# A change to a kernel

A Trainium2 kernel in raw Bass. Each change is traced through the code before it is run; then its result is given, and at the end why.

## The inputs

From the reference program:

~~~python
D_MODEL = 1024
BATCH = 1
SEQ = 256
DEPTH = 1
N_MEM = 256
SSD_EXPAND = 2
D_INNER = SSD_EXPAND * D_MODEL
SSD_HEAD_DIM = 64
SSD_HEADS = D_INNER // SSD_HEAD_DIM
SSD_GROUPS = 4
SSD_STATE = 128
CONV_WIDTH = 4
SSD_CHUNK = 128
XBC_DIM = D_INNER + 2 * SSD_GROUPS * SSD_STATE
MLA_HEADS = 16
QK_NOPE_DIM = 64
QK_ROPE_DIM = 32
QK_HEAD_DIM = QK_NOPE_DIM + QK_ROPE_DIM
V_HEAD_DIM = 64
Q_LORA_RANK = 384
KV_LORA_RANK = 256
ROPE_THETA = 10000.0
Q_BLOCK = 128
XA_HEADS = 4
XA_HEAD_DIM = D_MODEL // XA_HEADS
N_EXPERT_GROUPS = 4
EXPERTS_PER_GROUP = 8
N_EXPERTS = N_EXPERT_GROUPS * EXPERTS_PER_GROUP
TOP_K = 2
D_EXPERT = 256
RMS_EPS = 1e-6
IN_SPLITS = (D_INNER, XBC_DIM, SSD_HEADS, Q_LORA_RANK, KV_LORA_RANK, QK_ROPE_DIM, D_MODEL, D_MODEL)
IN_PROJ_DIM = D_INNER + XBC_DIM + SSD_HEADS + Q_LORA_RANK + KV_LORA_RANK + QK_ROPE_DIM + 2 * D_MODEL
PLE_DIM = 256
MIX_WIDTH = D_MODEL
HG_WIDTH = D_MODEL // 2
HG_HEADS = 4
HG_DK = HG_WIDTH // HG_HEADS
HG_CHUNK = 64
def setup_inputs(seed=0):
    out = dict(first_inputs(seed))
    for name, value in second_inputs(seed + 1).items():
        if name != "x":
            out[name + "_2"] = value
    return out
def setup_inputs(seed=0):
    import zlib
    import numpy as np
    out = dict(_drawn_inputs(seed))
    spreads = {}
    factors = {'ssd_norm': 3.183,
     'q_a_norm': 8.0,
     'kv_a_norm': 4.364,
     'norm_xattn': 5.792,
     'norm_mem': 3.575,
     'b_router_group': 22.523,
     'b_router_expert': 25.839,
     'hg_out_norm_2': 2.814,
     'norm_moe': 6.75,
     'sb_out_norm_2': 2.807}
    for name, (base, spread) in spreads.items():
        noise = np.random.default_rng([zlib.crc32(name.encode()), seed]).standard_normal(out[name].shape)
        drawn = base * np.exp(spread * noise) if base else spread * noise
        out[name] = jnp.asarray(drawn.astype(out[name].dtype))
    for name, factor in factors.items():
        out[name] = (out[name] * factor).astype(out[name].dtype)
    return out
~~~

## The kernel

This version passes the check below. Parts that the changes do not touch are left out, as marked.

~~~python
import numpy as np
import concourse.bass as bass
from concourse import mybir
F32 = mybir.dt.float32
F32R = mybir.dt.float32r
I32 = mybir.dt.int32
U8 = mybir.dt.uint8
ALU = mybir.AluOpType
ACT = mybir.ActivationFunctionType
AX = mybir.AxisListType
KB = 1024
NEG = -1.0e30
EPS = 1e-6
NRAW = 4
PIECE = 2048
CAP = 32
LOGEXP, SILU, SIGM = "natural_log_exp_and_others", "silu_and_others", "sigmoid_and_others"
class Marks:
    def __init__(self, nc):
        self.nc, self.sems, self.count, self.value = nc, {}, {}, {}
# ... lines 21 to 24 left out
    def did(self, name, *label, by=1):
        self.count[name] = self.count.get(name, 0) + by
        if label:
            self.value[label] = name, self.count[name]
        return self.sem(name), by
    def at(self, *label):
# ... lines 31 to 38 left out
        self.e, self.done = e, {}
    def wait_ge(self, sem, n):
        if sem is None:
            assert isinstance(self.e, Idle), n
            return
        key = sem.name
        if self.done.get(key, 0) < n:
            self.done[key] = n
            self.e.wait_ge(sem, n)
class Idle:
# ... lines 49 to 55 left out
    def If(self, cond):
        return self
# ... lines 58 to 61 left out
class Banks:
    def __init__(self, marks, tiles, name):
        self.marks, self.tiles, self.name = marks, tiles, name
        self.turn, self.uses, self.of = {}, {}, {}
    def reset(self):
        self.turn, self.uses = {}, {}
    def take(self, *use, among=(0, 1, 2, 3, 4, 5, 6, 7)):
        i = self.turn.get(among, 0)
        self.turn[among] = i + 1
        b = among[i % len(among)]
        n = self.uses.get(b, 0)
        self.uses[b] = n + 1
        self.of[use] = b
        self.marks.value["emptied", *use] = f"{self.name}{b}", n + 1
        return self.tiles[b], (self.marks.sem(f"{self.name}{b}"), n)
    def ps(self, *use):
        return self.tiles[self.of[use]]
    def emptied(self, *use):
        return self.marks.did(f"{self.name}{self.of[use]}")
def constants():
    p = np.arange(128)
    ident = np.eye(128, dtype=np.float32)
# ... lines 84 to 99 left out
    masks = np.zeros((128, 7, 128), np.float32)
    for i in range(7):
        L = 2 << i
# ... lines 103 to 109 stand in the diff
           "norm_final", "attn_pre_norm_2", "hg_out_norm_2", "sb_out_norm_2", "attn_post_norm_2", "ffn_pre_norm_2",
           "ffn_post_norm_2", "hg_lower_gamma_2")
# ... lines 112 to 169 left out
def build(nc, I, out, parts, vectors):
    at = [(nc.sbuf_base + 63) // 64 * 64]
    def sb(name, shape, dt, offset=None):
        n = 1 if dt == U8 else 4
        for s in shape[1:]:
            n *= s
        if offset is None:
            offset = at[0]
            at[0] += (n + 63) // 64 * 64
        return nc.alloc_sbuf_tensor_at(name, shape, dt, offset=offset)
# ... lines 180 to 183 left out
    lb, flag = sb("lb", [128, 32], F32), sb("flag", [128, 4], I32)
    xu_at = at[0]
    XUh, XUl = sb("XUh", [128, 8, 256], F32R), sb("XUl", [128, 8, 256], F32R)
# ... lines 187 to 192 stand in the diff
    rs_at = at[0]
    rs, ru = sb("rs", [128, 512], F32), sb("ru", [128, 256], F32)
    cs_at = at[0]
# ... lines 196 to 201 left out
    def R(name, shape, dt, offset):
        if name not in made:
            n = 4
            for s in shape[1:]:
                n *= s
            assert offset + n <= size, (name, offset + n, size)
            made[name] = sb(name, shape, dt, rbase + offset)
        return made[name]
# ... lines 210 to 216 stand in the diff
    dtb, alog, epsc, nea = small[:, 0:1], small[:, 1:2], small[:, 2:3], small[:, 3:4]
    dsk, brt, rcol, rcol8, rmoe = small[:, 4:20], small[:, 20:56], small[:, 56:58], small[:, 58:60], small[:, 60:62]
# ... lines 219 to 223 left out
    first = {name: p[0] for name, p in place.items()}
    moe0, moe1 = first["e_gate"], first["hz"]
    expert = {(n, e): i for n in ("gate", "up", "down") for e, i in enumerate(place["e_" + n])}
    ffn = {(n, c): i for n in ("gate", "up", "down") for c, i in enumerate(place["f_" + n])}
# ... lines 228 to 236 stand in the diff
        spare["whi", j] = sb(f"xhi{j}", [128, PIECE], F32, spare_at + j * 8 * KB)
# ... lines 238 to 244 stand in the diff
    def turn_of(i):
        return i if i < moe0 else i - moe1 + moe0
# ... lines 247 to 260 left out
    def plain_of(i):
        return raw_of(i).rearrange("p (a b) -> p a b", a=pieces[i][1])
    col, vec_at, nvec = {}, {}, 0
    for name, n in vectors.items():
        vec_at[name] = nvec
        col[name] = vec[:, nvec:nvec + n]
# ... lines 267 to 301 left out
    wr, lg = R("wr", [128, 8, 36], F32, 16 * KB), R("lg", [128, 2, 40], F32, 16 * KB + 1152)
    rt, rk = R("rt", [128, 256], F32, 16 * KB + 1536), R("rk", [128, 2, 64], F32, 18 * KB + 512)
# ... lines 304 to 321 stand in the diff
    sq, sk = R("sq", [128, 4, 256], F32, 16 * KB), R("sk", [128, 4, 256], F32, 20 * KB)
    sv = R("sv", [128, 2, 512], F32, 24 * KB)
# ... lines 324 to 348 left out
    def halves(ps, a=2):
        return ps[:, :].rearrange("p (a n) -> p a n", a=a)
    def pe_program(pe):
        w = Once(pe)
        def triple(ps, h, l, xh, xl, kt, ready=None, start=True, stop=True, loose=False):
# ... lines 354 to 372 left out
        def chunk_tok(name, c, xh, xl, kt, ready, banks=bank):
# ... lines 374 to 412 left out
        ps, free = bank.take("dt")
# ... lines 414 to 418 left out
        ps, free = bank.take("ckv_kpe")
# ... lines 420 to 425 left out
        ps, free = bank.take("dtk")
# ... lines 427 to 655 left out
        lg_ps, free = bank.take("lg")
# ... lines 657 to 666 left out
        ps, free = bank.take("n_moe", "ms")
# ... lines 668 to 674 left out
        for q in range(2):
            for j in range(2):
# ... lines 677 to 680 left out
                t.then_inc(*did("route_pe", "xtok", j, q))
        ps, free = bank.take("count")
        w.wait_ge(*free)
        w.wait_ge(*at_("route", "sel"))
# ... lines 685 to 687 left out
        ps, free = bank.take("rank")
        w.wait_ge(*free)
        pe.matmul(ps[:, 0:32], strict[:, :], sel[:, 0, :])
        pe.matmul(ps[:, 32:64], ones[:, :], sel[:, 0, :], start=True, stop=False)
        pe.matmul(ps[:, 32:64], strict[:, :], sel[:, 1, :], start=False, stop=True).then_inc(*did("route_pe", "rank_ps"))
# ... lines 693 to 708 stand in the diff
        chunk("hz", 1, XUh, XUl, 8, split_ready("n_pre2"), banks=ebank)
# ... lines 710 to 717 left out
        ps, free = ebank.take("rcol")
# ... lines 719 to 831 left out
        ps, free = ebank.take("n_post1", "ms")
# ... lines 833 to 861 left out
        ps, free = ebank.take("n_ffn", "ms", among=(0, 1, 2, 3))
# ... lines 863 to 873 left out
        def ple_proj(q):
# ... lines 875 to 881 left out
            else:
                t.then_inc(*did("w_used", "used", i))
        ple_proj(0)
        ple_proj(1)
        ps, free = ebank.take("n_post2", "ms", among=(4, 5, 6, 7))
        w.wait_ge(*free)
        row_sum("n_post2", ps[:, 0:256], T8).then_inc(*did("norm_pe", "n_post2", "ms"))
# ... lines 889 to 903 left out
        t.then_inc(*did("w_used", "used", i))
    routed = [("lg",), ("n_moe", "ms"), ("count",), ("rank",)] + [("xtok", j, q) for j in range(2) for q in range(2)]
    def pe_dense(pe, w):
        for use in routed:
            w.wait_ge(*at_("emptied", *use))
        ps, free = dbank.take("combT", among=(0, 1, 2, 3))
        w.wait_ge(*free)
        w.wait_ge(*at_("route", "comb"))
        for j in range(2):
            t = pe.transpose(ps[:, 128 * j:128 * j + 128], comb[:, j, :], ident)
        t.then_inc(*did("dense_pe", "dense", "combT"))
        ps, free = dbank.take("rrow", among=(0, 1, 2, 3))
        w.wait_ge(*free)
        for j in range(2):
            t = pe.matmul(ps[:, 128 * j:128 * j + 128], rmoe[:, j:j + 1].broadcast_to([128, 128]), ident)
        t.then_inc(*did("dense_pe", "dense", "rrow"))
        w.wait_ge(*at_("emptied", "combT"))
        w.wait_ge(*at_("emptied", "rrow"))
        yb = [dbank.take("dy", j, among=(4 + j,)) for j in range(4)]
        for _, free in yb:
            w.wait_ge(*free)
        def up(n, e):
            i = expert[n, e]
            x = plain_of(i)
            ps, free = dbank.take("dup", n, e, among=(0, 1, 2, 3))
            w.wait_ge(*free)
# ... lines 930 to 936 stand in the diff
            x = plain_of(i)
            w.wait_ge(*at_("loaded", i))
            w.wait_ge(*at_("dense", "scaled", e))
            for d in range(8):
# ... lines 941 to 948 stand in the diff
            for e in range(4 * g, 4 * g + 4):
                up("up", e)
                ps, free = dbank.take("cbt", e, among=(0, 1, 2, 3))
                w.wait_ge(*free)
                pe.matmul(ps[:, 0:256], ident[0:32, e:e + 1].broadcast_to([32, 128]), combT[0:32, :]).then_inc(*did("dense_pe", "cbt", e))
            for e in range(4 * g, 4 * g + 4):
                down(e)
    def pe_sparse(pe, w):
# ... lines 957 to 963 stand in the diff
                w.wait_ge(*free)
# ... lines 965 to 977 stand in the diff
            w.wait_ge(*free)
            for j in range(2):
                t = pe.transpose(ps[:, 128 * j:128 * j + 128], comb[:, j, :], ident)
            t.then_inc(*did("moe_pe", "moe", "combT"))
        def spread_positions():
            ps, free = sbank.take("posrow", among=(5,))
            w.wait_ge(*free)
            w.wait_ge(*at_("moe", "combT_out"))
            for k in range(2):
# ... lines 987 to 993 stand in the diff
                for e in range(4 * g, 4 * g + 4):
                    w.wait_ge(*at_("loaded", expert[name, e]))
                for k in range(8):
# ... lines 997 to 1003 stand in the diff
        def turn(g):
            ps, free = sbank.take("turn", g, among=(2, 3))
# ... lines 1006 to 1015 stand in the diff
                w.wait_ge(*free)
                dps.append(ps)
            w.wait_ge(*at_("emptied", "turn", g))
            for e in range(4 * g, 4 * g + 4):
                w.wait_ge(*at_("loaded", expert["down", e]))
            for f in range(2):
                for k in range(2):
# ... lines 1023 to 1029 stand in the diff
            for _, free in yb:
                w.wait_ge(*free)
            w.wait_ge(*at_("moe", "pt", g))
            w.wait_ge(*at_("emptied", "down", g, 0))
            w.wait_ge(*at_("emptied", "down", g, 1))
# ... lines 1035 to 1043 stand in the diff
        for g in range(8):
            up(g)
            if g == 0:
                spread_positions()
                yb = [sbank.take("sy", j, among=(4 + j,)) for j in range(4)]
            if g < 7:
# ... lines 1050 to 1058 stand in the diff
        def table(name):
            if state["table"] != name:
                state["table"] = name
                act.preload_act_table_set(name)
        def copy(out, in_, **kw):
            return act.activation(out, in_, ACT.Copy, **kw)
        def ahead(last, stop):
            while state["split"] <= last and state["split"] < stop:
# ... lines 1067 to 1070 left out
                w.wait_ge(*at_("loaded", i))
# ... lines 1072 to 1076 left out
                copy(h[:, 0:n], r).then_inc(*did("w_hi", "hi", i))
        def upcoming(name, c, stop=moe0):
            ahead(first[name] + c + 2, stop)
        def norm(nm, src, nt, D, gain, src_at, free_at, ng=1, hs=None, banks=bank):
# ... lines 1081 to 1085 left out
            act.activation(T8[:, 0:m, :], src[:, 0:m, :], ACT.Square).then_inc(*did("norm_act", nm, "sq" if n % 2 == 0 else "squares"))
# ... lines 1087 to 1108 left out
        def root(nm, r, banks, D=1024):
# ... lines 1110 to 1161 left out
        turn = 0
# ... lines 1163 to 1324 left out
        for mj in range(2):
            for r in range(2):
                w.wait_ge(*at_("xa_pT", mj, r))
                copy(PXT[mj][:, 2 * r:2 * r + 2, :], halves(bank.ps("xpT", mj, r))).then_inc(*bank.emptied("xpT", mj, r))
        for hd in range(4):
            w.wait_ge(*at_("xa_o", hd))
            copy(OXh[:, 2 * hd:2 * hd + 2, :], halves(bank.ps("xo_h", hd))).then_inc(*did("xa_act", "xa", "oh", hd))
        for c in range(4):
            upcoming("xo", c)
            w.wait_ge(*at_("n_xattn", "lo", 1))
            w.wait_ge(*at_("emptied", "xo", c))
# ... lines 1336 to 1347 left out
        for q in range(2):
            for j in range(2):
                w.wait_ge(*at_("xtok", j, q))
                copy(XT[:, j, 512 * q:512 * q + 512], bank.ps("xtok", j, q)[:, :], scale=rmoe[:, j:j + 1]).then_inc(*bank.emptied("xtok", j, q))
        w.wait_ge(*at_("route", "e_in"))
        e4 = rt[:, 32:40].rearrange("p (j n) -> p j n", j=2)
        act.activation(e4, e4, ACT.Exp).then_inc(*did("route_act", "route", "e"))
        w.wait_ge(*at_("route", "dl"))
# ... lines 1356 to 1369 stand in the diff
        for c in range(4):
            w.wait_ge(*at_("moe", "added", c))
# ... lines 1372 to 1383 left out
        ps = ebank.ps("n_pre2", "ms")
# ... lines 1385 to 1501 left out
        def ffn_act(c):
# ... lines 1503 to 1509 left out
            if c > 1:
                w.wait_ge(*at_("used", ffn["down", c - 2]))
            copy(fah[s][:, :, :], fhs[s][:, :, :]).then_inc(*did("ffn_act", "ffn", "hi", c))
# ... lines 1513 to 1524 left out
        for q in range(4):
            w.wait_ge(*(at_("ple_proj", q) if q < 3 else at_("used", first["ple_proj"])))
            copy(pp[:, 2 * q:2 * q + 2, :], halves(ebank.ps("ple_proj", q))).then_inc(*ebank.emptied("ple_proj", q))
        for c in range(4):
            w.wait_ge(*at_("post2", c))
            copy(XUh[:, 2 * c:2 * c + 2, :], H[:, 2 * c:2 * c + 2, :]).then_inc(*did("hx_act", "hx", "hi", c))
# ... lines 1531 to 1534 left out
        for j in range(2):
            w.wait_ge(*(at_("ple_last", 0) if j == 0 else at_("used", first["ple_gate"] + 3)))
            act.activation(pg[:, 6 + j, :], ebank.ps("ple_last", j)[:, 0:256], ACT.Sigmoid).then_inc(*ebank.emptied("ple_last", j))
    def act_dense(act, w, table):
        w.wait_ge(*at_("dense", "combT"))
        act.activation(combT[:, :], dbank.ps("combT")[:, 0:256], ACT.Copy).then_inc(*dbank.emptied("combT"))
        table(SILU)
        for e in range(32):
# ... lines 1543 to 1557 stand in the diff
                t = copy(wsl[c, g:g + 1], sbank.ps("gw", g)[c, e:e + 1])
            t.then_inc(*sbank.emptied("gw", g))
        gather(0)
        w.wait_ge(*at_("moe", "combT"))
        copy(combT[:, :], sbank.ps("combT")[:, 0:256]).then_inc(*sbank.emptied("combT"))
        marks.value["moe", "combT_out"] = marks.value["emptied", "combT"]
# ... lines 1564 to 1584 stand in the diff
            copy(Y[:, 0:512], sbank.ps("down", g, 0)[:, :]).then_inc(*sbank.emptied("down", g, 0))
    def dve_program(dve):
# ... lines 1587 to 1602 left out
        def norm(nm, src, nt, D, gain, dst, src_at, free_at, ng=1, hl=None):
# ... lines 1604 to 1608 left out
            if m2 < n:
                dve.tensor_tensor(T8[:, m2:n, :], src[:, m2:n, :], src[:, m2:n, :], ALU.mult).then_inc(*did("norm_dve", nm, "sq2"))
# ... lines 1611 to 1732 left out
        turn = 0
# ... lines 1734 to 1948 left out
                dve.tensor_tensor(T8b[:, 6:8, :], H[:, 6:8, :], col["norm_moe"][:, 6:8].unsqueeze(2).broadcast_to([128, 2, 256]),
                                  ALU.mult).then_inc(*did("norm_dve", "n_moe", "x", 3))
# ... lines 1951 to 1968 left out
        gm, gs, gw, m1, m2, dl, w1, w2_ = (pair(i) for i in range(8))
# ... lines 1970 to 1988 left out
        dve.tensor_tensor(dl, m2, m1, ALU.subtract).then_inc(*did("route_dve", "route", "dl"))
        first_of(ohs[:, :, 1, :], ea, m2, 32, s32)
        dve.tensor_tensor(sel[:, :, :], ohs[:, :, 0, :], ohs[:, :, 1, :], ALU.add).then_inc(*did("route_dve", "route", "sel"))
        dve.tensor_scalar(rk[:, 0, 32:40], iota[:, 0:8], -4.0 * CAP, None, ALU.mult).then_inc(*did("route_dve", "route", "below"))
        w.wait_ge(*at_("route", "e"))
        r_(dve.tensor_reduce(gs, e4, AX.X, ALU.add))
        w.wait_ge(*at_("count_ps"))
        dve.tensor_reduce(rt[:, 253:254], bank.ps("count")[:, 0:32], AX.X, ALU.max).then_inc(*bank.emptied("count"))
        w.wait_ge(*at_("emptied", "count"))
        dve.tensor_copy(flag[:, 0:1], rt[:, 253:254]).then_inc(*did("route_dve", "route", "flag"))
        dve.reciprocal(gw, gs).then_inc(*did("route_dve"))
        w.wait_ge(*at_("rank_ps"))
        ps = bank.ps("rank")
# ... lines 2002 to 2006 left out
        w.wait_ge(*at_("dma", "slots"))
        for j in range(2):
# ... lines 2009 to 2015 stand in the diff
        r_(dve.tensor_scalar(m1, w2_, 1.0, None, ALU.add))
# ... lines 2017 to 2021 left out
        dve.tensor_tensor(comb[:, :, 0:32], comb[:, :, 0:32], place2[:, :, 0, :], ALU.add).then_inc(*did("route_dve", "route", "comb"))
        dve.tensor_tensor(pgrp[:, :, :, :], comb[:, :, 32:34].unsqueeze(1).broadcast_to([128, 8, 2, 2]),
                          rk[:, 0, 32:40].unsqueeze(2).unsqueeze(3).broadcast_to([128, 8, 2, 2]), ALU.add).then_inc(*did("route_dve", "route", "free"))
        w.wait_ge(*at_("route", "flag"))
        most = dve.value_load(flag[0:1, 0:1])
        held_, counted = dict(w.done), dict(marks.count)
# ... lines 2028 to 2039 stand in the diff
            f = slice(4 * i, 4 * i + 4)
            for c in (2 * i, 2 * i + 1):
                w.wait_ge(*at_("moe", "added", c))
            dve.tensor_tensor(T8[:, f, :], H[:, f, :], H[:, f, :], ALU.mult).then_inc(*did("norm_dve", "n_final", "sq"))
# ... lines 2044 to 2047 left out
        dve.tensor_tensor(T8[:, 0:4, :], T8[:, 0:4, :], T8[:, 4:8, :], ALU.add).then_inc(*did("norm_dve"))
        w.wait_ge(*now("norm_dve"))
        dve.tensor_tensor(T8[:, 0:2, :], T8[:, 0:2, :], T8[:, 2:4, :], ALU.add).then_inc(*did("norm_dve", "n_final", "acc"))
# ... lines 2051 to 2271 left out
        for c in range(4):
            w.wait_ge(*(at_("ffn_y", c) if c < 3 else at_("used", ffn["down", 10])))
            dve.tensor_tensor(ff[:, 2 * c:2 * c + 2, :], halves(ebank.ps("ff", c)), ru2, ALU.mult).then_inc(*ebank.emptied("ff", c))
# ... lines 2275 to 2282 left out
        for c in range(4):
            f = slice(2 * c, 2 * c + 2)
            w.wait_ge(*at_("hx", "hi", c))
            rest(XUl[:, f, :], H[:, f, :], XUh[:, f, :]).then_inc(*did("ffn_dve", "hx", "lo", c))
        ahead(first["ple_gate"] + 2, end)
        def last(f, c):
            dve.tensor_tensor(pg[:, f, :], pg[:, f, :], pp[:, f, :], ALU.mult).then_inc(*did("ffn_dve"))
            w.wait_ge(*now("ffn_dve"))
            dve.tensor_tensor(H[:, f, :], H[:, f, :], pg[:, f, :], ALU.add).then_inc(*did("ffn_dve", "ple", "h", c))
# ... lines 2292 to 2296 left out
                ahead(first["ple_gate"] + 3, end)
        w.wait_ge(*at_("emptied", "ple_proj", 3))
# ... lines 2299 to 2313 stand in the diff
            w.wait_ge(*at_("used", expert["up", e]))
            dve.tensor_tensor(x, x, halves(dbank.ps("dup", "up", e)), ALU.mult).then_inc(*dbank.emptied("dup", "up", e))
            w.wait_ge(*at_("emptied", "dup", "up", e))
            w.wait_ge(*at_("cbt", e))
# ... lines 2318 to 2359 stand in the diff
        w.wait_ge(*at_("used", first["ssd_out"] + 7))
        w.wait_ge(*at_("n_ckv", "lo", 0))
# ... lines 2362 to 2369 left out
        pool.dma_start(wr[:, :, :], I["c_router"].rearrange("p (k n) -> p k n", k=8)).then_inc(*did("router", "dma", "router", by=16))
        w.wait_ge(*at_("xa_pT", 1, 1))
        pool.dma_start(slots[:, :], I["c_slots"]).then_inc(*did("slots", "dma", "slots", by=16))
        w.wait_ge(*at_("moe", "added", 3))
# ... lines 2374 to 2376 left out
    def sp_program(sp):
# ... lines 2378 to 2384 left out
        sp.dma_start(H[:, :, :], I["c_x"].rearrange("p (k n) -> p k n", k=8)).then_inc(*did("x", "dma", "x", by=16))
        for i in range(len(pieces)):
            load(i)
        for c in range(3):
            w.wait_ge(*at_("ple", "h", c))
            sp.dma_start(out[:, 512 * c:512 * c + 512].rearrange("p (k n) -> p k n", k=2), H[:, 2 * c:2 * c + 2, :]).then_inc(*did("out", by=16))
        for j in range(2):
            w.wait_ge(*at_("ple", "h", 3 + j))
            sp.dma_start(out[:, 1536 + 256 * j:1792 + 256 * j], H[:, 6 + j, :]).then_inc(*did("out", "dma", "out", by=16))
        w.wait_ge(*at_("dma", "out"))
    for program in (pe_program, act_program, dve_program, pool_program, sp_program):
# ... lines 2396 to 2402 stand in the diff
        def _(e):
            pe_program(e)
# ... lines 2405 to 2438 left out
~~~

## The check

Each version is built for the chip and then run in the instruction-level simulator with its race detector on. The run must end, and the outputs must be finite and agree with the reference within bounds. A version can fail by a data race, a semaphore race, a deadlock, NaN or inf, wrong values, a read of memory that it has not written, or a refusal by the build. The simulator fills memory that was never written with NaN and refuses most reads of bytes that still belong to an earlier tile.

## Change 1, to the kernel above

~~~diff
--- before.py
+++ after.py
@@ -103,7 +103,7 @@
         same = (p[:, None] // L) == (p[None, :] // L)
         masks[:, i, :] = same & ((p[:, None] % L) < L // 2) & ((p[None, :] % L) >= L // 2)
     reset = np.tile((np.arange(1024) % 64 != 0).astype(np.float32)[None, :], (128, 1))
-    slots = np.concatenate([np.tile(np.arange(256, dtype=np.float32)[None, :], (128, 1)),
+    slots = np.concatenate([np.tile(np.arange(128, dtype=np.float32)[None, :], (128, 1)),
                             (128 * np.arange(16)[None, :] + p[:, None]).astype(np.float32)], axis=1)
     return {"c_slots": slots, "c_mat": cst, "c_masks": masks.reshape(128, 7 * 128).astype(np.uint8), "c_reset": reset}
 VECTORS = ("conv_w", "conv_b", "norm_mix", "ssd_norm", "q_a_norm", "kv_a_norm", "norm_xattn", "norm_mem", "norm_moe",
@@ -187,6 +187,7 @@
     H = sb("H", [128, 8, 256], F32)
     t_at = at[0]
     T8, T8b = sb("T8", [128, 8, 256], F32), sb("T8b", [128, 8, 256], F32)
+    cst_at = at[0]
     cst, ones = sb("cst", [128, 896], F32), sb("ones", [128, 128], F32)
     masks, vec = sb("masks", [128, 896], U8), sb("vec", [128, 256], F32)
     small = sb("small", [128, 64], F32)
@@ -210,7 +211,7 @@
     psum = [nc.alloc_psum_tensor(f"ps{i}", [128, 512], F32) for i in range(8)]
     marks = Marks(nc)
     did, at_, now = marks.did, marks.at, marks.now
-    bank, sbank, dbank, ebank = (Banks(marks, psum, n) for n in ("bank", "sbank", "dbank", "ebank"))
+    bank, sbank, dbank, tbank, ebank = (Banks(marks, psum, n) for n in ("bank", "sbank", "dbank", "tbank", "ebank"))
     ident = cst[:, 0:128]
     n_qk, n_sl, n_st, tri, perm = (cst[:, 128 * i:128 * (i + 1)] for i in range(1, 6))
     invf, iota, falling = cst[:, 768:769], cst[:, 776:808], cst[:, 808:840]
@@ -228,9 +229,10 @@
     unsplit = {first["hz"], first["w_out2"], ffn["gate", 0], first["ple_gate"]}
     stock = [("raw", (moe0 + j) % NRAW) for j in range(2)] + [("wr", j) for j in (3, 4, 0, 1, 2, 5)]
     stock += [("raw", (moe0 + j) % NRAW) for j in (2, 3)] + [(x, (moe0 + j) % 3) for j in range(3) for x in ("whi", "wlo")]
-    stock += [("wr", 6), ("T8", 0), ("wr", 7)]
+    stock += [("wr", 6), ("wr", 8), ("T8", 0), ("T8b", 0), ("wr", 7)]
     spare = {("raw", j): raw[j] for j in range(NRAW)}
     spare.update({("wr", j): R(f"wr{j}", [128, PIECE], F32, (24 + 8 * j) * KB) for j in range(6)})
+    spare["wr", 8], spare["T8b", 0] = R("wr8", [128, PIECE], F32, 0), T8b[:, :, :].rearrange("p a n -> p (a n)")
     spare["wr", 7] = R("wr7", [128, PIECE], F32, 16 * KB)
     spare["wr", 6], spare["T8", 0] = R("wr6", [128, PIECE], F32, 8 * KB), T8[:, :, :].rearrange("p a n -> p (a n)")
     for j in range(3):
@@ -238,7 +240,7 @@
         spare["wlo", j] = sb(f"xlo{j}", [128, PIECE], F32, spare_at + (j + 3) * 8 * KB)
     held = {("wr", 0): ("used", first["xv"] + 3), ("wr", 1): ("xa_pT", 1, 1), ("wr", 2): ("xa_o", 3), ("wr", 3): ("xa_sc", 1),
             ("wr", 4): ("xa_sc", 1), ("wr", 5): ("xa_o", 3), ("wr", 6): ("used", first["xo"] + 3), ("T8", 0): ("n_moe", "ms"),
-            ("wr", 7): ("route", "free")}
+            ("wr", 7): ("route", "free"), ("wr", 8): ("used", first["xo"] + 3), ("T8b", 0): ("xtok", 1, 1)}
     home, since, split_since = [], [], []
     def plain(i):
         return moe0 <= i < moe1
@@ -304,18 +306,18 @@
     place2 = R("place2", [128, 2, 2, 32], F32, 20 * KB)
     ohs, sel = R("ohs", [128, 2, 2, 32], F32, 19 * KB), R("sel", [128, 2, 32], F32, 19 * KB + 512)
     pgrp, comb = sb("pgrp", [128, 8, 2, 2], F32, sm_at), sb("comb", [128, 2, 128], F32, cs_at)
-    combT, posrow = sb("combT", [128, 256], F32, cs_at + KB), sb("posrow", [128, 2, 256], F32, t_at + 14 * KB)
-    slots, wsl = R("slots", [128, 272], F32, 72 * KB), R("wsl", [128, 16], F32, 73 * KB + 128)
-    strict, eq = R("strict", [128, 128], F32, 73 * KB + 512), [R(f"speq{i}", [128, 256], F32, (74 + i) * KB) for i in range(2)]
+    combT, posrow = sb("combT", [128, 256], F32, cs_at + KB), R("posrow", [128, 2, 256], F32, 74 * KB)
+    slots, wsl = R("slots", [128, 144], F32, 72 * KB), R("wsl", [128, 16], F32, 72 * KB + 576)
+    strict = R("strict", [128, 128], F32, 74 * KB)
+    eq = [R("speq0", [128, 256], F32, 72 * KB + 640), sb("speq1", [128, 128], F32, cst_at + 5 * 512)]
     XT = sb("XT", [128, 2, 1024], F32, xu_at)
     Y = sb("Y", [128, 1024], F32, xu_at + 8 * KB)
-    shs = [sb(f"sphs{i}", [128, 256], F32, xu_at + (12 + i) * KB) for i in range(2)]
-    Xg = [R(f"Xg{i}", [128, 8, 128], F32, 4 * i * KB) for i in range(2)]
-    Pg = [sb("Pg0", [128, 2, 128], F32, rs_at), sb("Pg1", [128, 2, 128], F32, t_at + 9 * KB)]
-    PT = [sb(f"PT_{i}", [128, 256], F32, t_at + (10 + i) * KB) for i in range(2)]
-    aT = [sb(f"aT{i}", [128, 2, 128], F32, t_at + (12 + i) * KB) for i in range(2)]
-    iota128, sid = slots[:, 0:128], slots[:, 256:272]
-    dhs = [R(f"moehs{j}", [128, 2, 256], F32, 2 * j * KB) for j in range(4)]
+    Xg = sb("Xg", [128, 8, 128], F32, xu_at + 12 * KB)
+    Pg, shs = sb("Pg", [128, 2, 128], F32, rs_at), sb("sphs", [128, 256], F32, rs_at + KB)
+    aT, PT = sb("aT", [128, 2, 128], F32, rs_at + 2 * KB), sb("PT_", [128, 256], F32, cst_at + 512)
+    iota128, sid = slots[:, 0:128], slots[:, 128:144]
+    T8d = sb("T8d", [128, 8, 256], F32, xu_at)
+    dhs = [sb(f"moehs{j}", [128, 2, 256], F32, xu_at + (8 + 2 * j) * KB) for j in range(4)]
     reset = R("reset", [128, 1024], F32, 70 * KB)
     hq, hz = R("hq", [128, 4, 256], F32, 0), R("hz", [128, 4, 256], F32, 4 * KB)
     hv, hg = R("hv", [128, 2, 512], F32, 8 * KB), R("hg", [128, 4, 256], F32, 12 * KB)
@@ -693,16 +695,17 @@
         w.wait_ge(*at_("route", "flag"))
         most = pe.value_load(flag[0:1, 0:1])
         held_, counted = dict(w.done), dict(marks.count)
+        with pe.If(most <= CAP):
+            pe_sparse(pe, w)
+        w.done = dict(held_)
+        joined = marks.count["w_used"]
+        named = {i: at_("used", i)[1] for i in range(moe0, expert["down", 28])}
+        marks.count["w_used"] = counted["w_used"]
         with pe.If(most > CAP):
             pe_dense(pe, w)
-        w.done = dict(held_)
-        joined = marks.count["w_used"]
-        named = {i: at_("used", i)[1] for i in range(moe0, moe1)}
-        marks.count["w_used"] = counted["w_used"]
-        with pe.If(most <= CAP):
-            pe_sparse(pe, w)
         assert marks.count["w_used"] == joined and all(at_("used", i)[1] == n for i, n in named.items())
         w.done = held_
+        pe_last(pe, w)
         def split_ready(nm):
             return lambda k: at_(nm, "lo", k // 2)
         chunk_plain(first["hz"], XP, lambda k: at_("n_pre2", "x", k), "hz", 0)
@@ -930,7 +933,7 @@
             w.wait_ge(*at_("loaded", i))
             for j in range(2):
                 for k in range(8):
-                    t = pe.matmul(ps[:, 256 * j:256 * j + 256], x[:, k, 128 * j:128 * j + 128], T8b[:, k, :], start=k == 0, stop=k == 7)
+                    t = pe.matmul(ps[:, 256 * j:256 * j + 256], x[:, k, 128 * j:128 * j + 128], T8d[:, k, :], start=k == 0, stop=k == 7)
             t.then_inc(*did("w_used", "used", i))
         def down(e):
             i = expert["down", e]
@@ -941,8 +944,9 @@
                 ps = yb[d // 2][0][:, 256 * (d % 2):256 * (d % 2) + 256]
                 for k in range(2):
                     t = pe.matmul(ps, x[:, k, 128 * d:128 * d + 128], dhs[e % 4][:, k, :], start=e == k == 0 and d % 2 == 0,
-                                  stop=e == 31 and k == 1, skip_group_check=True)
-            t.then_inc(*did("w_used", "used", i))
+                                  stop=False, skip_group_check=True)
+            if e < 28:
+                t.then_inc(*did("w_used", "used", i))
         for g in range(8):
             for e in range(4 * g, 4 * g + 4):
                 up("gate", e)
@@ -957,7 +961,6 @@
         for use in routed:
             w.wait_ge(*at_("emptied", *use))
         def gather(g):
-            s = g % 2
             w.wait_ge(*at_("moe", "pg", g))
             for q in range(2):
                 ps, free = sbank.take("gx", g, q, among=(2, 3))
@@ -965,13 +968,13 @@
                 for r in range(4):
                     k = 4 * q + r
                     for j in range(2):
-                        t = pe.matmul(ps[:, 128 * r:128 * r + 128], XT[:, j, 128 * k:128 * k + 128], Pg[s][:, j, :], start=j == 0, stop=j == 1)
+                        t = pe.matmul(ps[:, 128 * r:128 * r + 128], XT[:, j, 128 * k:128 * k + 128], Pg[:, j, :], start=j == 0, stop=j == 1)
                 t.then_inc(*did("moe_pe", "gx", g, q))
             ps, free = sbank.take("gw", g, among=(2, 3))
             w.wait_ge(*free)
             w.wait_ge(*at_("route", "comb"))
             for j in range(2):
-                t = pe.matmul(ps[:, 0:4], Pg[s][:, j, :], comb[:, j, 4 * g:4 * g + 4], start=j == 0, stop=j == 1)
+                t = pe.matmul(ps[:, 0:4], Pg[:, j, :], comb[:, j, 4 * g:4 * g + 4], start=j == 0, stop=j == 1)
             t.then_inc(*did("moe_pe", "gw", g))
         def turn_positions():
             ps, free = sbank.take("combT", among=(4,))
@@ -987,7 +990,6 @@
                 t = pe.matmul(ps[:, 256 * k:256 * k + 256], ident[0:64, 32 + k:33 + k].broadcast_to([64, 128]), combT[0:64, :])
             t.then_inc(*did("moe_pe", "moe", "posrow"))
         def up(g):
-            x = Xg[g % 2]
             ps, free = sbank.take("up", g, among=(0, 1))
             w.wait_ge(*free)
             for n, name in enumerate(("gate", "up")):
@@ -997,7 +999,7 @@
                     w.wait_ge(*at_("emptied", "gx", g, k // 4))
                     for e in range(4):
                         o = 32 * e
-                        t = pe.matmul(ps[o:o + 32, 256 * n:256 * n + 256], x[:, k, o:o + 32], plain_of(expert[name, 4 * g + e])[:, k, :],
+                        t = pe.matmul(ps[o:o + 32, 256 * n:256 * n + 256], Xg[:, k, o:o + 32], plain_of(expert[name, 4 * g + e])[:, k, :],
                                       start=k == 0, stop=k == 7)
                         if k == 7:
                             t.then_inc(*did("w_used", "used", expert[name, 4 * g + e]))
@@ -1006,10 +1008,9 @@
             w.wait_ge(*free)
             w.wait_ge(*at_("emptied", "up", g))
             for k in range(2):
-                t = pe.transpose(ps[:, 128 * k:128 * k + 128], shs[g % 2][:, 128 * k:128 * k + 128], ident)
+                t = pe.transpose(ps[:, 128 * k:128 * k + 128], shs[:, 128 * k:128 * k + 128], ident)
             t.then_inc(*did("moe_pe", "turn", g))
         def down(g):
-            a = aT[g % 2]
             dps = []
             for f in range(2):
                 ps, free = sbank.take("down", g, f, among=(2, 3))
@@ -1023,7 +1024,7 @@
                     for e in range(4):
                         o = 32 * e
                         i = expert["down", 4 * g + e]
-                        t = pe.matmul(dps[f][o:o + 32, :], a[:, k, o:o + 32], plain_of(i)[:, k, 512 * f:512 * f + 512], start=k == 0, stop=k == 1)
+                        t = pe.matmul(dps[f][o:o + 32, :], aT[:, k, o:o + 32], plain_of(i)[:, k, 512 * f:512 * f + 512], start=k == 0, stop=k == 1)
                         if f == k == 1:
                             t.then_inc(*did("w_used", "used", i))
         def scatter(g):
@@ -1035,9 +1036,7 @@
             for d in range(8):
                 ps = yb[d // 2][0][:, 256 * (d % 2):256 * (d % 2) + 256]
                 c = slice(128 * d, 128 * d + 128)
-                t = pe.matmul(ps, Y[:, c], PT[g % 2][:, :], start=g == 0 and d % 2 == 0, stop=g == 7, skip_group_check=True)
-                if g == 7 and d in (1, 3, 5):
-                    t.then_inc(*did("moe_pe", "scattered", g, d // 2))
+                t = pe.matmul(ps, Y[:, c], PT[:, :], start=g == 0 and d % 2 == 0, stop=False, skip_group_check=True)
             t.then_inc(*did("moe_pe", "scattered", g))
         gather(0)
         turn_positions()
@@ -1050,9 +1049,37 @@
                 gather(g + 1)
             if g:
                 scatter(g - 1)
-            turn(g)
-            down(g)
-        scatter(7)
+            if g < 7:
+                turn(g)
+                down(g)
+    def pe_last(pe, w):
+        w.wait_ge(*at_("last", "act"))
+        w.wait_ge(*at_("last", "shs"))
+        ps, free = tbank.take("turn", among=(0,))
+        for k in range(2):
+            t = pe.transpose(ps[:, 128 * k:128 * k + 128], shs[:, 128 * k:128 * k + 128], ident)
+        t.then_inc(*did("last_pe", "last", "turn"))
+        dps = [tbank.take("down", f, among=(2 + f,))[0] for f in range(2)]
+        w.wait_ge(*at_("emptied", "turn"))
+        for e in range(28, 32):
+            w.wait_ge(*at_("loaded", expert["down", e]))
+        for f in range(2):
+            for k in range(2):
+                for e in range(4):
+                    o = 32 * e
+                    i = expert["down", 28 + e]
+                    t = pe.matmul(dps[f][o:o + 32, :], aT[:, k, o:o + 32], plain_of(i)[:, k, 512 * f:512 * f + 512], start=k == 0, stop=k == 1)
+                    if f == k == 1:
+                        t.then_inc(*did("w_used", "used", i))
+                    elif k == 1 and e == 3:
+                        t.then_inc(*did("last_pe", "last", "down"))
+        w.wait_ge(*at_("last", "pt"))
+        for d in range(8):
+            w.wait_ge(*at_("emptied", "down", d // 4))
+            ps = psum[4 + d // 2][:, 256 * (d % 2):256 * (d % 2) + 256]
+            t = pe.matmul(ps, Y[:, 128 * d:128 * d + 128], PT[:, :], start=False, stop=True, skip_group_check=True)
+            if d % 2:
+                t.then_inc(*did("last_pe", "last", "y", d // 2))
     def act_program(act):
         w = Once(act)
         state = {"table": None, "split": 0}
@@ -1356,14 +1383,21 @@
         act.activation(rt[:, 14:16], rt[:, 10:12], ACT.Exp).then_inc(*did("route_act", "route", "w"))
         w.wait_ge(*at_("route", "flag"))
         most = act.value_load(flag[0:1, 0:1])
-        held_ = dict(w.done)
+        held_, counted = dict(w.done), dict(marks.count)
         with act.If(most > CAP):
             act_dense(act, w, table)
         w.done = dict(held_)
+        joined = marks.count["last_act"]
+        marks.count["last_act"] = counted.get("last_act", 0)
         state["table"] = None
         with act.If(most <= CAP):
             act_sparse(act, w, copy, table)
+        assert marks.count["last_act"] == joined
         w.done = held_
+        w.wait_ge(*at_("last", "turn"))
+        copy(aT[:, :, :], halves(tbank.ps("turn")[:, 0:256])).then_inc(*tbank.emptied("turn"))
+        w.wait_ge(*at_("last", "down"))
+        copy(Y[:, 0:512], tbank.ps("down", 0)[:, :]).then_inc(*tbank.emptied("down", 0))
         state["table"], state["split"] = LOGEXP, moe1
         end = len(pieces)
         w.wait_ge(*at_("dt", "final_pre"))
@@ -1543,15 +1577,18 @@
             if e > 3:
                 w.wait_ge(*at_("used", expert["down", e - 4]))
             w.wait_ge(*at_("used", expert["gate", e]))
-            act.activation(dhs[e % 4][:, :, :], halves(dbank.ps("dup", "gate", e)), ACT.Silu).then_inc(*dbank.emptied("dup", "gate", e))
+            t = act.activation(dhs[e % 4][:, :, :], halves(dbank.ps("dup", "gate", e)), ACT.Silu)
+            t.then_inc(*dbank.emptied("dup", "gate", e))
         table(LOGEXP)
+        w.wait_ge(*at_("emptied", "dup", "gate", 31))
+        act.activation(wsl[0:1, 15:16], ones[0:1, 0:1], ACT.Copy).then_inc(*did("last_act", "last", "act"))
     def act_sparse(act, w, copy, table):
         def gather(g):
-            if g > 1:
-                w.wait_ge(*at_("used", expert["up", 4 * g - 5]))
+            if g:
+                w.wait_ge(*at_("used", expert["up", 4 * g - 1]))
             for q in range(2):
                 w.wait_ge(*at_("gx", g, q))
-                copy(Xg[g % 2][:, 4 * q:4 * q + 4, :], halves(sbank.ps("gx", g, q), 4)).then_inc(*sbank.emptied("gx", g, q))
+                copy(Xg[:, 4 * q:4 * q + 4, :], halves(sbank.ps("gx", g, q), 4)).then_inc(*sbank.emptied("gx", g, q))
             w.wait_ge(*at_("gw", g))
             for e in range(4):
                 c = slice(32 * e, 32 * e + 32)
@@ -1564,21 +1601,23 @@
         table(SILU)
         for g in range(8):
             w.wait_ge(*at_("used", expert["up", 4 * g + 3]))
-            if g > 1:
-                w.wait_ge(*at_("turn", g - 2))
-            act.activation(shs[g % 2][:, :], sbank.ps("up", g)[:, 0:256], ACT.Silu).then_inc(*did("moe_act", "moe", "silu", g))
+            if g:
+                w.wait_ge(*at_("turn", g - 1))
+            t = act.activation(shs[:, :], sbank.ps("up", g)[:, 0:256], ACT.Silu)
+            if g == 7:
+                t.then_inc(*did("last_act", "last", "act"))
+                marks.value["moe", "silu", 7] = marks.value["last", "act"]
+                table(LOGEXP)
+                return
+            t.then_inc(*did("moe_act", "moe", "silu", g))
             if g == 0:
                 w.wait_ge(*at_("moe", "posrow"))
-                w.wait_ge(*at_("xtok", 1, 1))
                 copy(posrow[:, :, :], halves(sbank.ps("posrow"))).then_inc(*sbank.emptied("posrow"))
-            if g < 7:
-                gather(g + 1)
-            else:
-                table(LOGEXP)
+            gather(g + 1)
             w.wait_ge(*at_("turn", g))
-            if g > 1:
-                w.wait_ge(*at_("used", expert["down", 4 * g - 5]))
-            copy(aT[g % 2][:, :, :], halves(sbank.ps("turn", g)[:, 0:256])).then_inc(*sbank.emptied("turn", g))
+            if g:
+                w.wait_ge(*at_("used", expert["down", 4 * g - 1]))
+            copy(aT[:, :, :], halves(sbank.ps("turn", g)[:, 0:256])).then_inc(*sbank.emptied("turn", g))
             w.wait_ge(*at_("used", expert["down", 4 * g + 3]))
             if g:
                 w.wait_ge(*at_("scattered", g - 1))
@@ -2009,7 +2048,7 @@
             dve.tensor_scalar(eq[j][:, 0:128], iota128, comb[:, j, 32:33], None, ALU.is_equal).then_inc(*did("route_dve"))
         w.wait_ge(*now("route_dve"))
         for j in range(2):
-            t = dve.scalar_tensor_tensor(out=Pg[0][:, j, :], in0=iota128, scalar=comb[:, j, 33:34], in1=eq[j][:, 0:128],
+            t = dve.scalar_tensor_tensor(out=Pg[:, j, :], in0=iota128, scalar=comb[:, j, 33:34], in1=eq[j][:, 0:128],
                                          op0=ALU.is_equal, op1=ALU.add)
         t.then_inc(*did("route_dve", "moe", "pg", 0))
         w.wait_ge(*at_("route", "w"))
@@ -2028,12 +2067,18 @@
         with dve.If(most > CAP):
             dve_dense(dve, w)
         w.done = dict(held_)
-        joined = marks.count["joined"]
-        marks.count["joined"] = counted.get("joined", 0)
+        joined = marks.count["last_dve"]
+        marks.count["last_dve"] = counted.get("last_dve", 0)
         with dve.If(most <= CAP):
             dve_sparse(dve, w)
-        assert marks.count["joined"] == joined
+        assert marks.count["last_dve"] == joined
         w.done = held_
+        w.wait_ge(*at_("used", expert["down", 31]))
+        dve.tensor_copy(Y[:, 512:1024], tbank.ps("down", 1)[:, :]).then_inc(*tbank.emptied("down", 1))
+        for j in range(4):
+            w.wait_ge(*at_("last", "y", j))
+            dve.tensor_tensor(H[:, 2 * j:2 * j + 2, :], H[:, 2 * j:2 * j + 2, :], halves(psum[4 + j]), ALU.add).then_inc(
+                *did("joined", "moe", "added", j))
         state["split"] = moe1
         end = len(pieces)
         for i in range(2):
@@ -2299,15 +2344,12 @@
         for j in range(2):
             w.wait_ge(*at_("emptied", "ple_last", j))
             last(slice(6 + j, 7 + j), 3 + j)
-    def add_y(dve, w, banks, name, done):
-        for j in range(4):
-            w.wait_ge(*at_(*done(j)))
-            dve.tensor_tensor(H[:, 2 * j:2 * j + 2, :], H[:, 2 * j:2 * j + 2, :], halves(banks.ps(name, j)), ALU.add).then_inc(
-                *did("joined", "moe", "added", j))
     def dve_dense(dve, w):
         w.wait_ge(*at_("dense", "rrow"))
-        dve.tensor_tensor(T8b[:, :, :], T8b[:, :, :], dbank.ps("rrow")[:, 0:256].unsqueeze(1).broadcast_to([128, 8, 256]),
-                          ALU.mult).then_inc(*dbank.emptied("rrow"))
+        for k in range(8):
+            t = dve.scalar_tensor_tensor(out=T8d[:, k, :], in0=H[:, k, :], scalar=col["norm_moe"][:, k:k + 1], in1=dbank.ps("rrow")[:, 0:256],
+                                         op0=ALU.mult, op1=ALU.mult)
+        t.then_inc(*dbank.emptied("rrow"))
         for e in range(32):
             x = dhs[e % 4][:, :, :]
             w.wait_ge(*at_("emptied", "dup", "gate", e))
@@ -2318,42 +2360,46 @@
             dve.tensor_tensor(x, x, dbank.ps("cbt", e)[:, 0:256].unsqueeze(1).broadcast_to([128, 2, 256]),
                               ALU.mult).then_inc(*dbank.emptied("cbt", e))
             marks.value["dense", "scaled", e] = marks.value["emptied", "cbt", e]
-        add_y(dve, w, dbank, "dy", lambda j: ("used", expert["down", 31]))
+        dve.memset(shs[:, :], 0.0).then_inc(*did("last_dve", "last", "shs"))
+        dve.memset(PT[:, :], 0.0).then_inc(*did("last_dve", "last", "pt"))
     def dve_sparse(dve, w):
         def gather(g):
-            s = g % 2
-            if g > 1:
-                w.wait_ge(*at_("gx", g - 2, 1))
+            w.wait_ge(*at_("gw", g - 1))
             for j in range(2):
                 w.wait_ge(*now("moe_dve"))
                 dve.tensor_scalar(eq[j][:, 0:128], iota128, pgrp[:, g, j, 0:1], None, ALU.is_equal).then_inc(*did("moe_dve"))
                 w.wait_ge(*now("moe_dve"))
-                t = dve.scalar_tensor_tensor(out=Pg[s][:, j, :], in0=iota128, scalar=pgrp[:, g, j, 1:2], in1=eq[j][:, 0:128],
+                t = dve.scalar_tensor_tensor(out=Pg[:, j, :], in0=iota128, scalar=pgrp[:, g, j, 1:2], in1=eq[j][:, 0:128],
                                              op0=ALU.is_equal, op1=ALU.add)
             t.then_inc(*did("moe_dve", "moe", "pg", g))
         w.wait_ge(*at_("route", "free"))
-        w.wait_ge(*at_("xtok", 1, 1))
         for g in range(8):
-            x = shs[g % 2]
             if g < 7:
                 gather(g + 1)
             w.wait_ge(*at_("moe", "silu", g))
             w.wait_ge(*at_("emptied", "gw", g))
-            dve.scalar_tensor_tensor(out=x[:, :], in0=x[:, :], scalar=wsl[:, g:g + 1], in1=sbank.ps("up", g)[:, 256:512],
-                                     op0=ALU.mult, op1=ALU.mult).then_inc(*sbank.emptied("up", g))
+            t = dve.scalar_tensor_tensor(out=shs[:, :], in0=shs[:, :], scalar=wsl[:, g:g + 1], in1=sbank.ps("up", g)[:, 256:512],
+                                         op0=ALU.mult, op1=ALU.mult)
+            if g < 7:
+                t.then_inc(*sbank.emptied("up", g))
+            else:
+                t.then_inc(*did("last_dve", "last", "shs"))
             w.wait_ge(*at_("emptied", "posrow"))
             w.wait_ge(*now("moe_dve"))
             dve.tensor_scalar(eq[0][:, :], posrow[:, 0, :], sid[:, g:g + 1], None, ALU.is_equal).then_inc(*did("moe_dve"))
             w.wait_ge(*now("moe_dve"))
-            if g > 1:
-                w.wait_ge(*at_("scattered", g - 2))
-            dve.scalar_tensor_tensor(out=PT[g % 2][:, :], in0=posrow[:, 1, :], scalar=sid[:, g:g + 1], in1=eq[0][:, :],
-                                     op0=ALU.is_equal, op1=ALU.add).then_inc(*did("moe_dve", "moe", "pt", g))
+            if g:
+                w.wait_ge(*at_("scattered", g - 1))
+            t = dve.scalar_tensor_tensor(out=PT[:, :], in0=posrow[:, 1, :], scalar=sid[:, g:g + 1], in1=eq[0][:, :],
+                                         op0=ALU.is_equal, op1=ALU.add)
+            if g == 7:
+                t.then_inc(*did("last_dve", "last", "pt"))
+                return
+            t.then_inc(*did("moe_dve", "moe", "pt", g))
             w.wait_ge(*at_("used", expert["down", 4 * g + 3]))
             if g:
                 w.wait_ge(*at_("scattered", g - 1))
             dve.tensor_copy(Y[:, 512:1024], sbank.ps("down", g, 1)[:, :]).then_inc(*sbank.emptied("down", g, 1))
-        add_y(dve, w, sbank, "sy", lambda j: ("scattered", 7, j) if j < 3 else ("scattered", 7))
     def pool_program(pool):
         w = Once(pool)
         pool.memset(ones[:, :], 1.0).then_inc(*did("in_pool", "ones"))
@@ -2396,7 +2442,7 @@
         program(Idle())
     known = dict(marks.value)
     marks.count = {}
-    for b in (bank, sbank, dbank, ebank):
+    for b in (bank, sbank, dbank, tbank, ebank):
         b.reset()
     with nc.Block() as block:
         @block.tensor
~~~

### Trace

1. Hunks in order.
- `slots` constant: 272 to 144 columns.
- `cst_at` is a marker; `tbank` is a new bank tracker over the same eight PSUM banks.
- `stock` gains `("wr", 8)` (R 0-8 KB) and `T8b`, with `held` entries.
- Scratch moves: `posrow`, `strict`, `eq`, `wsl`, `Xg`, `Pg`, `shs`, `aT`, `PT`, `T8d`, `dhs`.
- PE: sparse is emitted before dense; the group-7 tail becomes `pe_last`, shared by both branches.
- ACT: `last_act`, tail copies after the branches, single `Xg`/`shs`/`aT`.
- DVE: `last_dve`, tail copy and add outside the branches, `T8d` computed from `H`, single `Pg`/`PT`.
- `tbank` joins the reset loop.

2. Byte layout in R. `slots` is 144*4 = 576 bytes at 72 KB. `wsl` takes 576..640. `eq[0]` takes 640..1664, ending at 73 KB+640. `strict` takes 74 KB..74 KB+512 and `posrow` 74..76 KB, where the old `speq1` also ended. `sid` is `slots[:, 128:144]`, matching the new constant's second part, and `iota128` still covers 0..127. The only overlap among these is `strict` with `posrow`. ACT writes `posrow` after `("moe", "posrow")`, which PE issues after the `rank` matmuls; the tensor page says matmuls complete in program order, so `strict` is finished. The writer of `strict` is in left-out lines.

3. The XU region is 16 KB: `XT` 0-8, `Y` 8-12, `Xg` 12-16 in sparse; `T8d` 0-8, `dhs` 8-16 in dense. Could `T8d` overwrite `XT` while ACT writes it? DVE waits for `("dense", "rrow")`, and PE first waits on every `routed` emptied mark, `xtok` included. In the `rs` region `Pg` is at 0, `shs` at 1 KB, `aT` at 2 KB over `ru`; each is 1 KB, and together they fit in the 3 KB before `cs_at`. First writes of `shs` and `aT` follow PE work that itself follows `pg 0`, hence the earlier norm.

4. Constant overlays. `PT` at `cst_at + 512` covers columns 128..383, which are `n_qk` and `n_sl`; `speq1` at 5*512 bytes covers 640..767, which is `perm`. `ident`, `n_st`, `tri`, `invf`, `iota` stay intact. Is an overlaid constant read in the second layer? The readers are all in left-out lines; nothing printed after the branch names `n_qk`, `n_sl` or `perm`. It stays an unseen point, not a finding.

5. Weight slots. The stock is 2+6+2+6+5 = 21. Piece 17 goes to `wr8`, held by `used xo+3`, the same mark as the adjoining `wr6`. Piece 19 goes to `T8b`, held by `("xtok", 1, 1)`; the xtok loop ends at q=1, j=1, the earlier `lg` matmuls precede it on PE, and the old `Pg1`, `PT`, `aT`, `posrow` tenants at t_at+9..16 KB have moved. Neither hold depends on an expert weight, so no load cycle arises. Dense no longer reads `T8b`: it forms `H * norm_moe gain * rrow` in `T8d`, with one PSUM input, which the PSUM page allows. `H` is unchanged until the tail.

6. Sparse PE banks, by hand. gather(0): gx on 2, 3, gw on 2. g=0: up on 0; gather(1) gx on 3, 2, gw on 3; turn(0) on 2; down on 3, 2. Six takes per trip keep that parity. g=6: up on 0, gather(7) 3, 2, 3, scatter(5), turn(6) on 2, down(6) on 3, 2. g=7: up(7) on bank 1, then scatter(6), which waits for `emptied down 6 0` and `6 1`. `turn(6)` had waited for `emptied up 6`, so bank 0 is free.

7. `pe_last` drops the wait on `free`. Are its banks clear? Sparse: bank 0 and banks 2, 3 as in step 6. Dense: banks 0-3 rotate through gate, up, cbt; the last gates are drained before `last act` through `w.wait_ge(*at_("emptied", "dup", "gate", 31))`, and ups and cbts before `down(31)` through `("dense", "scaled", 31)`. Banks 4-7 hold the running sum, and `start=False` continues it.

8. Single-buffer hazards. `Xg`: ACT gather(g) waits `used up 4g-1`. `Pg`: DVE gather(g) waits `gw g-1`, PE's last read of it. `shs`: ACT waits `turn g-1`. `aT`: ACT waits `used down 4g-1`. `PT`: DVE waits `scattered g-1`. `Y`: both halves wait `scattered g-1`. In the tail, `aT` and `Y` are rewritten after `last turn` and `last down`, both behind scatter(6) and down(6) on PE.

9. Could these waits form a cycle? Trip g=0: PE up(0), positions, gather(1) needing pg 1; DVE gives pg 1 after gw 0. gw(1) on bank 3 needs gx(1,0) emptied; ACT reaches gather(1) after silu 0 and posrow. turn(0) needs up 0 emptied, which needs silu 0 and gw 0. Trip g=1: pg 2 needs gw 1 and DVE past its Y copy, which needs down 3. PE scatter(0) needs pt 0 and both downs; DVE's PT for g=1 waits scattered 0, which PE reaches before turn(1). Trip 7: ACT returns after silu, DVE waits that through the alias on `last act`, then `PT` after scattered 6. Every wait points backwards.

10. Semaphore counts. `w_used`: both branches go gate, up, down per group, with 7*12+8 = 92 increments, dense skipping e >= 28; `pe_last` adds the last four. `last_act` reaches 1 in each branch. `last_dve`: shs 1, pt 2 in each. `last_pe`: turn 1, down 2 (f=0, k=1, e=3), y 3..6. DVE waits `used down 31` for the second half; PE waits `emptied down d//4`, 0 for d 0-3, matching `Y[:, 0:512]`.

11. Dense tail values: `shs` and `PT` are zero, so `aT`, down and `Y` are zero and banks 4-7 gain zero. `Y` over `dhs[0..1]` is written after PE's earlier down matmuls. Nothing unwritten is read: `Y`, `aT`, `PT`, `shs` all get a writer on both paths.

12. After the tail, `H` gains `psum[4+j]` after `last y j`; the matmul at odd d of each bank carries the increment, so PE is past that bank. Later writers of `T8` and the `XU` scratch follow `moe added`, where printed. ACT leaves with `LOGEXP` loaded, matching `state["table"]`.

13. Weighing: no printed line shows a fault. The riskiest new access is `PT` over `n_qk`/`n_sl`, whose other readers are not shown; a second-layer use would read overwritten bytes. The riskiest shown one is the `turn` transpose into bank 0 without a free wait, closed by `w.wait_ge(*at_("emptied", "up", g))` in `turn(6)` and by the `last` waits. The forecast is a pass.

Verdict before the run: it passes the check (chance of passing: 80 in 100).

### Result

The version deadlocked.

~~~text
DeadlockException: Deadlock detected!
simulate(): machine quiescent with 52 timeline(s) still parked — deadlock:
  core 0 I-10738: parked on SemWait { wait: SyncWait { sync_type: semaphore, id: 116, ant_name: Some("s_moe_pe"), wait_mode: sem_ge_imm, wait_value: Some(5), wait_reg: None }, receive_overhead_ns: 8 }
  core 0 I-12376: parked on SemWait { wait: SyncWait { sync_type: semaphore, id: 120, ant_name: Some("s_sbank5"), wait_mode: sem_ge_imm, wait_value: Some(1), wait_reg: None }, receive_overhead_ns: 11 }
  core 0 I-13079: parked on SemWait { wait: SyncWait { sync_type: semaphore, id: 178, ant_name: Some("s_joined"), wait_mode: sem_ge_imm, wait_value: Some(4), wait_reg: None }, receive_overhead_ns: 8 }
[cut]
~~~

## Trying a fix

The three printed waits fit ACT at `("moe", "posrow")`, the fifth `s_moe_pe` mark (two `gx`, `gw`, `combT`, `posrow`), DVE at `emptied posrow` on `s_sbank5`, and a reader of `("moe", "added", 3)`, joined 4. The wait that holds PE is in the cut part. PE must be stopped in `spread_positions`. `dbank` and `sbank` both write the label `("emptied", "combT")`, and the last `take` wins. The change emits `pe_dense` after `pe_sparse`, so the label ends as dbank0, count 1. ACT then copies it into `combT_out`, and the sparse PE waits for an increment that only the skipped dense branch makes. The alias must name `sbank4`. A label of its own for the sparse use supplies that whatever the branch order. The other printed labels of these trackers differ.

~~~diff
--- before.py
+++ after.py
@@ -978,5 +978,5 @@
             t.then_inc(*did("moe_pe", "gw", g))
         def turn_positions():
-            ps, free = sbank.take("combT", among=(4,))
+            ps, free = sbank.take("moe", "combT", among=(4,))
             w.wait_ge(*free)
             for j in range(2):
@@ -1597,6 +1597,6 @@
         gather(0)
         w.wait_ge(*at_("moe", "combT"))
-        copy(combT[:, :], sbank.ps("combT")[:, 0:256]).then_inc(*sbank.emptied("combT"))
-        marks.value["moe", "combT_out"] = marks.value["emptied", "combT"]
+        copy(combT[:, :], sbank.ps("moe", "combT")[:, 0:256]).then_inc(*sbank.emptied("moe", "combT"))
+        marks.value["moe", "combT_out"] = marks.value["emptied", "moe", "combT"]
         table(SILU)
         for g in range(8):
~~~

`combT_out` now resolves to sbank4, count 1, which the sparse ACT copy increments, while the dense wait keeps its own label. No count or byte moves. PE can then issue `posrow`, and ACT and DVE go on. The risk is what the early stop hid: the later trips with single buffers, the shared tail, and the overlays on `rs`, `cst` and the new weight slots, whose other users are partly in left-out lines. A pass is likelier than not. Chance of passing: 77 in 100.

The patched version passed the check.

The run confirms that the shared label was the fault on the sparse branch, which the failing run's waits show was taken. The dense branch's own wait on its label was probably not exercised, and the patched version was not run on a chip. The patch cures the fault and gives up no overlap and no part of the change. `take` still stores labels by use alone, so a tracker name in that key would be another place to mend.

## Why change 1 failed

The rule comes from the code: `take` stores `self.marks.value["emptied", *use]` without the tracker's name, so of two branches that name a use alike, the one that PE emits later decides what a lookup made after both `take` calls gets, as the alias line in `act_sparse` does. The earlier kernel emitted dense first, so the sparse `take` came last and the alias was right. A chip would hang too: the emitted wait names a semaphore that nothing on that path raises.

The trace in hindsight. Step 9 went wrong. It passed "Trip g=0: PE up(0), positions, gather(1) needing pg 1" and ended "Every wait points backwards" without resolving `w.wait_ge(*at_("moe", "combT_out"))` to a semaphore and value. Step 1 had noted that sparse is now emitted before dense, yet no step asked which labels both branches write.

Step 10 counted increments correctly (92 per branch, then four more), but checked only counts, not which semaphore a label names.

The risk named in step 13, `PT` over `n_qk` and `n_sl`, is also in the patched version, which passes with it. Step 13's "no printed line shows a fault" was false: the `take` method, the two "combT" calls and the alias line in `act_sparse` are printed and show it.

To carry over. When a change swaps the emission order of two branches that share a label table, list every label both branches write and resolve each wait and alias on it to its semaphore and value; the last write before the lookup decides.
